# A change to a kernel

A Trainium2 kernel in Tile. Each change is traced through the code before it is run; then its result is given, and at the end why.

## The inputs

From the reference program:

~~~python
D_MODEL = 1024
BATCH = 1
SEQ = 512
DEPTH = 1
N_POOL_GROUPS = 4
POOL_GROUP_DIM = 128
POOL_WIDTH = N_POOL_GROUPS * POOL_GROUP_DIM
POOL_WINDOWS = (2, 4, 8, 16)
ATT_HEADS = 4
ATT_QK_DIM = 64
ATT_V_DIM = 2 * ATT_QK_DIM
ATT_QK_WIDTH = ATT_HEADS * 2 * ATT_QK_DIM
ATT_WIDTH = ATT_HEADS * ATT_V_DIM
Q_BLOCK = 128
REC_HEADS = 4
REC_K_DIM = 128
REC_V_DIM = 128
REC_K_WIDTH = REC_HEADS * REC_K_DIM
REC_WIDTH = REC_HEADS * REC_V_DIM
REC_CHUNK = 64
N_BRANCHES = 3
FFN_HIDDEN = ((math.ceil(8 * D_MODEL / 3) + 255) // 256) * 256
NORM_EPS = 1e-6
IN_SIZES = (
    POOL_WIDTH,
    ATT_QK_WIDTH, ATT_QK_WIDTH, ATT_WIDTH,
    REC_K_WIDTH, REC_K_WIDTH, REC_K_WIDTH,
    REC_WIDTH, REC_WIDTH,
    N_BRANCHES * D_MODEL,
)
IN_COLS = (POOL_WIDTH + 2 * ATT_QK_WIDTH + ATT_WIDTH + 3 * REC_K_WIDTH
           + 2 * REC_WIDTH + N_BRANCHES * D_MODEL)
kernel_name = "hybrid_pool_diffattn_hgrn2_encoder"
_drawn_inputs = setup_inputs
def setup_inputs(seed: int = 0) -> dict:
    key = jax.random.key(seed)
    ks = jax.random.split(key, 21)
    f32 = jnp.float32
    nrm = lambda k, shape: jax.random.normal(k, shape, f32)
    return {
        "x": nrm(ks[0], (BATCH, SEQ, D_MODEL)),
        "norm1_g": 1.0 + 0.02 * nrm(ks[1], (DEPTH, D_MODEL)),
        "w_in": nrm(ks[2], (DEPTH, D_MODEL, IN_COLS)) * D_MODEL ** -0.5,
        "pool_w": nrm(ks[3], (DEPTH, N_POOL_GROUPS, POOL_GROUP_DIM, POOL_GROUP_DIM)) * POOL_GROUP_DIM ** -0.5,
        "pool_scale": 1.0 + 0.1 * nrm(ks[4], (DEPTH, POOL_WIDTH)),
        "lam_q1": 0.1 * nrm(ks[5], (DEPTH, ATT_QK_DIM)),
        "lam_k1": 0.1 * nrm(ks[6], (DEPTH, ATT_QK_DIM)),
        "lam_q2": 0.1 * nrm(ks[7], (DEPTH, ATT_QK_DIM)),
        "lam_k2": 0.1 * nrm(ks[8], (DEPTH, ATT_QK_DIM)),
        "diff_norm_g": 1.0 + 0.02 * nrm(ks[9], (DEPTH, ATT_V_DIM)),
        "hgrn_lb": 0.5 * nrm(ks[10], (2, DEPTH, REC_K_WIDTH)),
        "hgrn_norm_g": 1.0 + 0.02 * nrm(ks[11], (DEPTH, REC_V_DIM)),
        "w_up_pool": nrm(ks[12], (DEPTH, POOL_WIDTH, D_MODEL)) * POOL_WIDTH ** -0.5,
        "w_up_attn": nrm(ks[13], (DEPTH, ATT_WIDTH, D_MODEL)) * ATT_WIDTH ** -0.5,
        "w_up_rec": nrm(ks[14], (DEPTH, REC_WIDTH, D_MODEL)) * REC_WIDTH ** -0.5,
        "w_out": nrm(ks[15], (DEPTH, D_MODEL, D_MODEL)) * D_MODEL ** -0.5,
        "norm2_g": 1.0 + 0.02 * nrm(ks[16], (DEPTH, D_MODEL)),
        "w_ffn_in": nrm(ks[17], (DEPTH, D_MODEL, 2 * FFN_HIDDEN)) * D_MODEL ** -0.5,
        "w_ffn_out": nrm(ks[18], (DEPTH, FFN_HIDDEN, D_MODEL)) * FFN_HIDDEN ** -0.5,
        "final_norm_g": 1.0 + 0.02 * nrm(ks[19], (D_MODEL,)),
    }
def setup_inputs(seed=0):
    import zlib
    import numpy as np
    out = dict(_drawn_inputs(seed))
    spreads = {}
    factors = {'lam_q1': 64.0,
     'lam_k2': 3.634,
     'diff_norm_g': 6.507,
     'hgrn_norm_g': 22.987,
     'norm2_g': 4.542,
     'final_norm_g': 8.061,
     'pool_scale': 3.42}
    for name, (base, spread) in spreads.items():
        noise = np.random.default_rng([zlib.crc32(name.encode()), seed]).standard_normal(out[name].shape)
        drawn = base * np.exp(spread * noise) if base else spread * noise
        out[name] = __import__('jax').numpy.asarray(drawn.astype(out[name].dtype))
    for name, factor in factors.items():
        out[name] = (out[name] * factor).astype(out[name].dtype)
    return out
~~~

## The kernel

This version passes the check below. Parts that the changes do not touch are left out, as marked.

~~~python
from contextlib import ExitStack, contextmanager
from itertools import islice
import numpy as np
import concourse.bass as bass
import concourse.tile as tile
from concourse import mybir
from concourse.masks import make_identity
from concourse._compat import with_exitstack
F32 = mybir.dt.float32
F32R = mybir.dt.float32r
U8 = mybir.dt.uint8
AF = mybir.ActivationFunctionType
ALU = mybir.AluOpType
PSUM = bass.MemoryType.PSUM
P = 128
S = 512
D = 1024
NB = S // P
KT = D // P
# ... lines 20 to 27 left out
def strided(t, offset, dims):
    return bass.AP(tensor=t.tensor, offset=t.offset + offset, ap=[list(t.ap[0])] + [list(d) for d in dims])
# ... lines 30 to 65 left out
def encoder_kernel(ctx: ExitStack, tc: tile.TileContext, x, norm1_g, w_in, pool_w, pool_scale,
# ... lines 67 to 74 left out
    def mm(out_, lhsT, rhs, start, stop, chain=False):
# ... lines 76 to 80 left out
        pipe.t += max(0.107, n * 0.0004167 + 0.002) if rhs.dtype == F32R else max(0.216, n * 0.001667 + 0.004)
    def transpose(out_, in_, idn):
        tc.keep_in_program_order(nc.tensor.transpose(out_, in_, idn))
        pipe.t += 0.108
    def pad(where, nbytes, name):
        where.tile([P, nbytes // 4], F32, name=name, bufs=1)
    pad(ctx.enter_context(pool("top", side="right")), 192, "top")
    const = ctx.enter_context(pool("const"))
    wraw = ctx.enter_context(pool("wraw", 2))
    wsp = ctx.enter_context(pool("wsp", 3))
    small = ctx.enter_context(pool("small", 5))
    psum = ctx.enter_context(pool("psum", 3, space=PSUM))
    def bank(name, shape=(P, 512)):
        return psum.tile(list(shape), F32, name=name, bufs=2 if name == "tp" else 3)
    x2d = x[0]
    xblk = x2d.rearrange("(b p) d -> b p d", p=P)
    warm = const.tile([P, 1], F32, name="warm")
    nc.vector.memset(warm, 0.0)
    warmed = nc.scalar.activation(out=warm, in_=warm, func=AF.Exp).ins
    ident = const.tile([P, P], F32, name="ident")
    make_identity(nc, ident)
    fixed = const.tile([P, 2], F32, name="fixed")
    onesD, minus1 = fixed[:, 0:1], fixed[:, 1:2]
    nc.vector.memset(onesD, 1.0 / P)
    nc.vector.memset(minus1, -1.0)
    mhalf = const.tile([P, 8], F32, name="mhalf")
    nc.vector.memset(mhalf, -0.5)
    masks = const.tile([P, len(LEVELS), P], U8, name="masks")
    vcol = const.tile([P, 14], F32, name="vcol")
    gain_a = const.tile([P, 1], F32, name="gain_a")
    lb = const.tile([P, 8], F32, name="lb")
    om = const.tile([P, 8], F32, name="om")
    nlam = const.tile([P, 1], F32, name="nlam")
    pscale = vcol[:, 0:4]
    gain_r = vcol[:, 13:14]
    def pow_mhalf(dst, src):
        return nc.gpsimd.tensor_tensor(out=dst, in0=src, in1=mhalf[:, :src.shape[1]], op=ALU.pow).ins
    def rsqrt_eps(dst, mean):
        ms = small.tile([P, 8], F32, name="ms")[:, :mean.shape[1]]
        eng = nc.vector if mean.space == PSUM else nc.gpsimd
        eng.tensor_scalar(out=ms, in0=mean, scalar1=1.0, scalar2=EPS, op0=ALU.mult, op1=ALU.add)
        return pow_mhalf(dst, ms)
    LAST, FF = {}, {}
    class Chunk:
        def __init__(self, src, a, b, where=None):
            self.src, self.a, self.b, self.raw, self.left, self.where = src, a, b, None, 0, where
        def ready(self):
            return self.where is None or self.where in LAST
        def load(self):
            self.raw = (LAST[self.where] if self.where else wraw).tile([P, self.a, self.b], F32, name="raw")
            return nc.sync.dma_start(out=self.raw, in_=self.src).ins
    class Part:
        def __init__(self, chunk, view, a, b, wpool=None, skip=0):
            self.chunk, self.view, self.a, self.b, self.wpool, self.skip = chunk, view, a, b, wpool, skip
            chunk.left += 1
        def ready(self):
            return True
        def split(self):
            self.hi, self.lo = split_w(self.view(self.chunk.raw), self.a, self.b, self.wpool, self.skip)
            self.chunk.left -= 1
    def split_w(view, a, b, wpool=None, skip=0):
# ... lines 142 to 148 stand in the diff
        def __init__(self):
            self.jobs, self.chunks, self.parts = [], [], []
            self.i = self.c = self.p = 0
            self.held = 0
            self.loaded = None
        limit = 3
        def add(self, parts, body):
            self.jobs.append((parts, body))
            for p in parts:
                if p not in self.parts:
                    self.parts.append(p)
                if p.chunk not in self.chunks:
                    self.chunks.append(p.chunk)
        def pump(self, need=()):
            while True:
                live = [c for c in self.chunks[:self.c] if c.left and not c.where]
                if self.c < len(self.chunks) and len(live) < 2 and self.chunks[self.c].ready():
                    with tc.issue_after(self.loaded) if self.loaded else ExitStack():
                        self.loaded = self.chunks[self.c].load()
                    self.c += 1
                    continue
                if self.p < len(self.parts):
                    p = self.parts[self.p]
                    if p.ready() and p.chunk.raw is not None and (p in need or p.wpool or self.held < self.limit):
                        p.split()
                        self.held += 0 if p.wpool else 1
                        self.p += 1
                        continue
                return
        def stream(self, n):
            for parts, body in islice(self.jobs, self.i, self.i + n):
                self.i += 1
                self.pump(parts)
                yield from body(*parts)
                later = [p for ps, _ in self.jobs[self.i:self.i + 1] for p in ps]
                self.held -= sum(1 for p in parts if p not in later and not p.wpool)
                self.pump()
    jobs = Jobs()
    class PairChunk:
        def __init__(self, src1, src2):
            self.srcs, self.raw, self.left = (src1, src2), None, 0
            self.where = None
        def ready(self):
            return self.where is None or self.where in LAST
        def load(self):
            self.raw = (LAST[self.where] if self.where else wraw).tile([P, 2, KT, P], F32, name="raw")
            self.sums = None
            for c, src in enumerate(self.srcs):
                last = nc.sync.dma_start(out=self.raw[:, c], in_=src).ins
            return last
        def add(self, where=None, after=((), ())):
            half = KT // 2 * P
            sums = self.sums = (LAST["ws"].tile([P, 4, half], F32, name="sums", bufs=1)
                                if where is None else FF["hid0"][:, where:where + 4, :])
            w11, w12 = strided(self.raw, 0, [[1, half]]), strided(self.raw, half, [[1, half]])
            with behind(after[0]):
                nc.vector.tensor_tensor(out=strided(sums, 0, [[2 * half, 2], [1, half]]),
                                        in0=strided(self.raw, 0, [[3 * half, 2], [1, half]]),
                                        in1=strided(self.raw, 2 * half, [[0, 2], [1, half]]), op=ALU.add)
            with behind(after[1]):
# ... lines 209 to 211 left out
    def behind(after):
        with ExitStack() as st:
            for i in after:
                st.enter_context(tc.issue_after(i))
            yield
    class PairPart:
# ... lines 218 to 221 left out
        def ready(self):
            after = self.chunk.after[self.which]
            return (after is None or after in FF) and (self.which in (0, 3) or "ws" in LAST)
        def split(self):
            y1 = FF.get("y1", ()) if self.which == 1 else ()
            with behind(FF.get(self.chunk.after[self.which], ()) + y1):
                self.sums_and_split()
        def sums_and_split(self):
            k = KT // 2
            if self.which in (1, 2):
                if self.chunk.sums is None:
                    self.chunk.add()
                view = self.chunk.sums[:, 2:4] if self.which == 1 else self.chunk.sums[:, 0:2]
                hi = LAST["ws"].tile([P, 2, k * P], F32R, name="shi")
                nc.scalar.copy(out=hi, in_=view)
                lo = LAST["ws"].tile([P, 2, k * P], F32R, name="slo")
                on_dve = nc.vector.tensor_tensor(out=lo, in0=view, in1=hi.bitcast(F32), op=ALU.subtract).ins
                FF.setdefault(f"s12_{self.chunk.name}", (on_dve,))
# ... lines 240 to 247 left out
    def pair_parts(name, src1, src2, after=(None,) * 4, skip=0):
        ch = PairChunk(src1, src2)
        ch.name = name
        ch.after = after
        return [PairPart(ch, i, skip) for i in range(4)]
    def product(ps, part, n, r, start):
        terms = [(part.hi, r[0]), (part.hi, r[1]), (part.lo, r[0])]
        for i, (w, m) in enumerate(terms):
            for k in range(KT // 2):
                mm(ps, w[:, n, k, :], m[:, k, :], start and i == 0 and k == 0,
# ... lines 258 to 260 left out
    class Forms:
        def __init__(self, hT):
            h, t = KT // 2, S // 2
            blocks = {n: tuple(x[:, a * h:a * h + h, b * t:b * t + t] for x in hT)
                      for n, a, b in (("r11", 0, 0), ("r12", 0, 1), ("r21", 1, 0), ("r22", 1, 1))}
            self.__dict__.update(blocks)
        def make(self, pool_, full, v):
# ... lines 268 to 276 left out
            def dve(form, **kw):
                with tc.issue_after(last[0]) if last[0] else ExitStack():
                    last[0] = form(**kw).ins
            def done(i):
                on_act = nc.scalar.copy(out=hi[:, i], in_=v[i]).ins
                setattr(self, order[i], (hi[:, i], lo[:, i]))
                dve(tt, out=lo[:, i], in0=v[i], in1=hi[:, i].bitcast(F32), op=ALU.subtract)
                return on_act, last[0]
            tt, stt = nc.vector.tensor_tensor, nc.vector.scalar_tensor_tensor
            for c in (slice(0, P), slice(P, t)):
                r11, r12, r22, v0, v1, v2 = (x[:, :, c] for x in (f["r11"], f["r12"], f["r22"], *v[:3]))
                dve(tt, out=v0, in0=r22, in1=r12, op=ALU.subtract)
                last[0] = LAST["hT_lo"] if c.start == 0 else last[0]
# ... lines 290 to 296 left out
    class SplitForms(Forms):
        def stream(self, pool_, work):
# ... lines 299 to 308 left out
            def parts(i, n, v):
                nc.scalar.copy(out=hi[:, i], in_=v)
# ... lines 311 to 323 left out
            yield step
            stt(out=n2, in0=d, scalar=-1.0, in1=n2, op0=ALU.mult, op1=ALU.subtract)
            yield step
            parts(1, "n2", n2)
            yield step
            n4 = total("r21")
            yield step
            parts(0, "d", d)
            yield step
            stt(out=n4, in0=n2, scalar=-1.0, in1=n4, op0=ALU.mult, op1=ALU.subtract)
            yield step
            parts(3, "n4", n4)
    def col_parts(w, nk, c0, ncols, step=None):
        v = w.rearrange("(kt p) c -> p kt c", p=P)
        step = step or 2048 // nk
        per = 1024 // nk
        for c in range(c0, c0 + ncols, step):
            n = min(step, c0 + ncols - c)
            ch = Chunk(v[:, :, c:c + n], nk, n)
            for j in range(0, n, per):
                yield Part(ch, lambda raw, j=j: raw[:, :, j:j + per], nk, per)
    def row_parts(w, kt0, nk, c0, wpool=None):
        v = w.rearrange("(kt p) c -> p kt c", p=P)
        for k in range(kt0, kt0 + nk, 4):
            n = min(4, kt0 + nk - k)
            ch = Chunk(v[:, k:k + n, c0:c0 + 512], n, 512)
            for j in range(0, n, 2):
                yield Part(ch, lambda raw, j=j: raw[:, j:j + 2, :], 2, 512, wpool)
    def quarter_parts(w, c0, n, where=None, skip=0):
        v = w.rearrange("(kt p) c -> p kt c", p=P)
        for c in range(0, n, 256):
            ch = Chunk(v[:, :, c0 + c:c0 + c + 256], KT, 256, where if c else None)
            yield slice(c, c + 256), [Part(ch, lambda raw, j=j: raw[:, j:j + 4, :], 4, 256, None, skip)
                                       for j in (0, 4)]
    def cols_mm(ps, part, r, nk, sub=0, lo_col=0, n=512, r_lo_last=False):
        c = slice(lo_col, lo_col + n)
        ws = slice(sub * P, sub * P + P)
        terms = [(part.hi, r[0]), (part.hi, r[1]), (part.lo, r[0])]
        if r_lo_last:
            terms[1:] = terms[:0:-1]
        for i, (w, m) in enumerate(terms):
            for k in range(nk):
                mm(ps[:, c], w[:, k, ws], m[:, k, c], i == 0 and k == 0, i == 2 and k == nk - 1)
                if k % 2:
                    yield
    def rows_mm(ps, a, bs, parts, per, ks=range(KT)):
        terms = [(a[0], "hi"), (a[1], "hi"), (a[0], "lo")]
        for i, (l, j) in enumerate(terms):
            for k in ks:
                mm(ps, l[:, k, bs], getattr(parts[k // per], j)[:, k % per, :],
                   i == 0 and k == 0, i == 2 and k == KT - 1)
                if k % 2:
                    yield
    def norm_rows(src, g_b, work, after=None):
        sq = work.tile([P, D], F32, name="hrow")
        ss = small.tile([P, 1], F32, name="ss")
        with tc.issue_after(after) if after is not None else ExitStack():
            on_act = nc.scalar.activation(out=sq, in_=src, func=AF.Square, scale=D ** -0.5, accum_out=ss).ins
        rstd = small.tile([P, 1], F32, name="rstd")
        rsqrt_eps(rstd, ss)
# ... lines 384 to 390 stand in the diff
        hi, lo = hT
        pt = bank(where, (P, 4, P))
        for j in range(4):
            c = half * 4 + j
            transpose(pt[:, j, :], h[:, c * P:(c + 1) * P], ident)
        ks = slice(half * 4, half * 4 + 4)
        bs = slice(b * P, (b + 1) * P)
        on_act = nc.scalar.copy(out=hi[:, ks, bs], in_=pt).ins
        if full is not None:
            nc.scalar.copy(out=full[:, ks, bs], in_=pt)
        with tc.issue_after(after) if after is not None else ExitStack():
            LAST["hT_lo"] = nc.vector.tensor_tensor(out=lo[:, ks, bs], in0=pt, in1=hi[:, ks, bs].bitcast(F32),
                                                    op=ALU.subtract).ins
        LAST["hT_hi"] = on_act
        return on_act
    stA = ExitStack()
    hTp = stA.enter_context(pool("hTp"))
    gp = stA.enter_context(pool("gp", 4))
    GATE = {}
    stY = ExitStack()
    def y_arena(stack, name):
        return stack.enter_context(pool(name, side="right")).tile([P, 4160], F32R, name="y_arena")
    def y_views(arena):
        return tuple(arena[:, i * 2048:i * 2048 + 2048].rearrange("p (h t) -> p h t", h=4) for i in range(2))
    yr = y_arena(stY, "yr")
    hT = (hTp.tile([P, KT, S], F32R, name="hT_hi"), hTp.tile([P, KT, S], F32R, name="hT_lo"))
    w_in2 = w_in[0]
    w_cols = w_in2.rearrange("(kt p) c -> p kt c", p=P)
    st0 = ExitStack()
    xp = st0.enter_context(pool("xp", 4))
    xw = st0.enter_context(pool("xw", 3))
    xg = st0.enter_context(pool("xg"))
    xraw = st0.enter_context(pool("xraw", 3))
    g_b = xg.tile([P, D], F32, name="g1b")
    vecs = xg.tile([14, P], F32, name="vecs")
    g_rows = xg.tile([KT, P], F32, name="g1r")
    with tc.issue_after(warmed):
        nc.scalar.dma_start(out=g_rows, in_=norm1_g.rearrange("o (k p) -> (o k) p", p=P))
    xt, first_raw = [], []
    held = None
    for b in range(NB):
        t = xp.tile([P, D], F32, name="xin")
        if b == 2:
            nc.gpsimd.tensor_copy(out=t[:, 0:1], in_=xt[0][:, 0:1])
        with tc.issue_after(held) if held is not None else ExitStack():
            held = nc.sync.dma_start(out=t, in_=xblk[b]).ins
        xt.append(t)
        if b >= 1:
            c = OFF[("rq", "rf", "rb")[b - 1]]
            t = xraw.tile([P, KT, P], F32, name="raw0")
            with tc.issue_after(held):
                held = nc.sync.dma_start(out=t, in_=w_cols[:, :, c:c + P]).ins
            first_raw.append(t)
    nc.sync.dma_start(out=vecs[0:4, :], in_=pool_scale.rearrange("o (g p) -> (o g) p", p=P))
    nc.sync.dma_start(out=vecs[4:12, :], in_=hgrn_lb.rearrange("d o (h p) -> (d o h) p", p=P))
    nc.sync.dma_start(out=vecs[12:13, :], in_=diff_norm_g)
    nc.sync.dma_start(out=vecs[13:14, :], in_=hgrn_norm_g)
    lam4 = xg.tile([P, 4, 64], F32, name="lam4")
    for i, l in enumerate((lam_q1, lam_k1, lam_q2, lam_k2)):
        nc.sync.dma_start(out=lam4[:, i, :], in_=l.broadcast_to([P, 64]))
    maskf = xg.tile([P, len(LEVELS), P], F32, name="maskf")
    nc.sync.dma_start(out=maskf, in_=c_masks)
    def busy(n):
        ps = bank("mm")
        for _ in range(n):
            mm(ps[:, 0:P], ident, ident, True, True)
# ... lines 457 to 471 stand in the diff
    for _ in range(11):
        mm(ps[:, 0:256], probe[:, 32:32 + P], probe[:, 0:256], True, True)
    class First:
        wpool = None
    first = []
    def first_split(after, lo_after=None):
        f = First()
# ... lines 479 to 496 stand in the diff
        transpose(vt[:, 0:14], vecs, ident[0:14, 0:14])
        nc.vector.tensor_copy(out=vcol, in_=vt[:, 0:14])
        nc.vector.tensor_scalar(out=gain_a, in0=vcol[:, 12:13], scalar1=1.0 - (0.8 - 0.6), scalar2=None, op0=ALU.mult)
        raw_lb = vcol[:, 4:12]
        sm = xg.tile([P, 8], F32, name="sm")
        rs = xg.tile([P, 8], F32, name="rs")
        nc.vector.tensor_tensor(out=sm, in0=raw_lb, in1=raw_lb, op=ALU.subtract)
        nc.scalar.activation(out=sm, in_=sm, func=AF.Exp)
        nc.vector.reciprocal(out=rs, in_=sm)
        nc.vector.tensor_tensor(out=sm, in0=sm, in1=rs, op=ALU.mult)
        nc.vector.tensor_tensor(out=lb, in0=sm, in1=sm, op=ALU.subtract)
        nc.vector.tensor_scalar(out=om, in0=lb, scalar1=-1.0, scalar2=1.0, op0=ALU.mult, op1=ALU.add)
        lsum = xg.tile([P, 2], F32, name="lsum")
        ltmp = xg.tile([P, 64], F32, name="ltmp")
        for i in range(2):
            nc.vector.tensor_tensor_reduce(out=ltmp, in0=lam4[:, 2 * i, :], in1=lam4[:, 2 * i + 1, :], scale=1.0,
                                           scalar=0.0, op0=ALU.mult, op1=ALU.add, accum_out=lsum[:, i:i + 1])
        nc.scalar.activation(out=lsum, in_=lsum, func=AF.Exp)
        nc.vector.tensor_tensor(out=nlam, in0=lsum[:, 1:2], in1=lsum[:, 0:1], op=ALU.subtract)
        nc.vector.tensor_scalar(out=nlam, in0=nlam, scalar1=0.8 - 0.6, scalar2=None, op0=ALU.subtract)
# ... lines 517 to 526 stand in the diff
    st0.close()
    def head_norm(o_ps, tmp, gain, r0=None, bufs=2, slack=0.0):
        og = tmp.tile([P, S], F32, name="og", bufs=bufs)
        sq = tmp.tile([P, S], F32, name="sqo", bufs=bufs)
        nc.scalar.activation(out=sq, in_=o_ps, func=AF.Square)
        nc.scalar.activation(out=og, in_=o_ps, func=AF.Copy, scale=gain)
        yield ("w", 1.3, slack)
        sp = bank("tp")
        for b in range(NB):
            mm(sp[:, b:b + 1], sq[:, b * P:(b + 1) * P], onesD, True, True)
        r = small.tile([P, NB], F32, name="rso")
        if r0 is None:
            rsqrt_eps(r, sp[:, 0:NB])
        else:
            m = small.tile([P, NB], F32, name="mo")
            nc.vector.tensor_tensor(out=m, in0=sp[:, 0:NB], in1=r0, op=ALU.mult)
            nc.vector.tensor_tensor(out=m, in0=m, in1=r0, op=ALU.mult)
            nc.vector.tensor_scalar(out=m, in0=m, scalar1=EPS, scalar2=None, op0=ALU.add)
            pow_mhalf(r, m)
            nc.vector.tensor_tensor(out=r, in0=r, in1=r0, op=ALU.mult)
        yield ("w", 3.55, slack)
        rb = bank("tp")
        for b in range(NB):
            transpose(rb[:, b * P:(b + 1) * P], r[:, b:b + 1].to_broadcast([P, P]), ident)
        return og, rb
    def new_y(yp):
        return yp.tile([P, 4, S], F32R, name="y_hi"), yp.tile([P, 4, S], F32R, name="y_lo")
    class Merged:
        def __init__(self):
            self.halves = []
        def grow(self, pool_):
            self.halves.append(pool_.tile([P, 4, S], F32, name="merged"))
        def __getitem__(self, at):
            p, k, c = at
            return self.halves[k // 4][p, k % 4, c]
    merged = Merged()
    gate_sb = {}
    PAD = 8
    def gate_tile():
        return gp.tile([P, S + 2 * PAD], F32, name="gate")
    def gate_job(idx, dt, extra=None, after=None):
        def body(part):
            if after:
                yield ("e", after, 0.0)
            ps = bank("mm")
            yield from cols_mm(ps, part, hT, KT)
            sg = GATE[extra].tile([P, S], F32, name="gate2") if extra else gate_tile()[:, 0:S]
            nc.scalar.activation(out=sg, in_=ps, func=AF.Sigmoid)
            gate_sb[idx, dt] = sg
        return body
    def gate_pair_bodies(idx, dt):
        c = {}
        def sigmoid(out_, in_, scale=1.0):
            nc.scalar.activation(out=out_, in_=in_, func=AF.Sigmoid, scale=scale)
        def first(part):
            f = LAST["gforms"]
            c["x"], c["zy"] = bank("mm")[:, 0:256], bank("rc")
            c["a"], c["b"] = (gate_tile()[:, 0:S] for _ in range(2))
            gate_sb[idx, dt], gate_sb[idx, dt + 1] = c["a"], c["b"]
            yield from product(c["x"], part, 0, f.r11, True)
            nc.scalar.copy(out=c["a"][:, 0:256], in_=c["x"])
            yield from product(c["zy"][:, 0:256], part, 1, f.r21, True)
        def second(part):
            f = LAST["gforms"]
            c["y"] = c["zy"][:, 256:]
            yield from product(c["x"], part, 1, f.n2, False)
            nc.scalar.copy(out=c["a"][:, 256:], in_=c["x"])
            yield from product(c["y"], part, 0, f.n1, True)
            FF["y1"] = (nc.scalar.copy(out=c["b"][:, 256:], in_=c["y"]).ins,)
        def third(part):
            f = LAST["gforms"]
# ... lines 598 to 601 left out
        def fourth(part):
            sigmoid(c["b"][:, 256:], c["b"][:, 256:], -1.0)
            sigmoid(c["a"], c["a"])
            yield from product(c["x"], part, 0, LAST["gforms"].n4, False)
            sigmoid(c["b"][:, 0:256], c["x"], -1.0)
        return first, second, third, fourth
    def up_job(idx, dt, y, first, last_hl):
        def body(part):
            ps = bank("mm")
            yield from cols_mm(ps, part, y(), 4, dt % 2)
            if part.skip and dt % 2:
                mm(bank("tp"), part.lo[:, 3, P:2 * P], y()[0][:, 3, :], True, True)
# ... lines 614 to 620 left out
            if last_hl:
                hi, lo = last_hl()
                nc.scalar.copy(out=hi[:, dt, :], in_=total)
# ... lines 624 to 626 left out
    class Branch:
# ... lines 628 to 631 left out
        def add_gates(self, dts, extra=None, after=None):
            for dt in dts:
                jobs.add([next(self.gates)], gate_job(self.idx, dt, extra, after))
# ... lines 635 to 671 left out
    def first_front_job():
        front_tiles(0)
        for i in range(3):
            yield from cols_mm(ps0[i], first[i], hT, KT, 0, 256, 256)
            front_evac(0, i, ps0[i])
        mark("F0")
    def front_job(h, i):
        def body(part):
# ... lines 680 to 683 left out
            ps = bank("mm")
            yield from cols_mm(ps, part, hT, KT)
# ... lines 686 to 689 left out
    def values_job(cs, evac, last):
        def body(*parts):
            for b in range(NB):
                ps = bank("mm")[:, 0:256]
                yield from rows_mm(ps, hT, slice(b * P, (b + 1) * P), parts, 4)
                evac(b, cs, ps)
# ... lines 696 to 698 left out
    def v_rec_evac(b, cs, ps):
        nc.scalar.copy(out=v_rec[:, b, cs], in_=ps)
    def rec_gate_job(h):
        def body(part):
            ps = bank("mm")
            yield from cols_mm(ps, part, hT, KT)
# ... lines 705 to 710 left out
    def rec_scan(h):
# ... lines 712 to 722 left out
        def key_copy(n):
            kc = rh.tile([P, S], F32, name="kc", bufs=3)
            nc.scalar.copy(out=strided(kc, 0, [[2 * n, S // (2 * n)], [n, 2], [1, n]]),
# ... lines 726 to 730 left out
        ps = bank("rc", (P, NB, P))
        for b in range(NB):
            bs = slice(b * P, (b + 1) * P)
            mm(ps[:, b, :], kd[:, bs], q[:, bs], True, True)
        nc.scalar.copy(out=pt, in_=ps)
# ... lines 736 to 738 left out
        while n < P:
            nb2 = S // (2 * n)
            ps = bank("rc", (P, NB, P))
            for b in range(NB):
                ks = kc[:, b * P:(b + 1) * P]
                qs = strided(kq, b * P, [[2 * n, P // (2 * n)], [S + n, 2], [1, n]])
                mm(ps[:, b, :], ks, qs, True, True)
# ... lines 746 to 767 left out
        for d in range(2):
            ps = bank(("rc", "tp")[d], (P, NB, P))
            for j in range(3):
                b = j + d
                transpose(ps[:, j, :], kq[:, 2 + d, b * P:(b + 1) * P], ident)
            nc.scalar.copy(out=kT[:, 3 * d:3 * d + 3, :], in_=ps[:, 0:3, :])
# ... lines 774 to 778 left out
        for d in range(2):
            ps = bank(("rc", "tp")[d], (P, NB, P))
            order = (0, 1, 2) if d == 0 else (2, 1, 0)
            for j in order:
                mm(ps[:, j, :], kT[:, 3 * d + j, :], vs[j + d], True, True)
            for prev, j in zip((None,) + order, order):
                own = st[:, 3 * d + j, :]
                if prev is None:
                    nc.scalar.copy(out=own, in_=ps[:, j, :])
# ... lines 788 to 792 left out
        ps = bank("rc")
        for b in range(NB):
            o = ps[:, b * P:(b + 1) * P]
            mm(o, vs[b], pt[:, b, :], True, False)
            for d in range(2):
                if 0 <= b - 1 + 2 * d < NB:
                    j = b - 1 if d == 0 else b
                    mm(o, st[:, 3 * d + j, :], kq[:, 1 - d, b * P:(b + 1) * P], False, b == (0 if d else 3) or d == 1)
# ... lines 801 to 805 left out
        nc.scalar.copy(out=y_rec[0][:, h, :], in_=og)
# ... lines 807 to 809 left out
    vparts = list(quarter_parts(w_in2, OFF["ri"], 512, None, 192))
# ... lines 811 to 816 left out
    jobs.jobs.append((first, lambda *_: first_front_job()))
# ... lines 818 to 820 left out
    for i, (cs, parts) in enumerate(vparts):
        jobs.add(parts, values_job(cs, v_rec_evac, "V" if i else None))
# ... lines 823 to 830 left out
    def first_query_job(part):
        ATT["aq0"] = bank("mm")
        yield from cols_mm(ATT["aq0"], part, hT, KT)
    jobs.add([next(cols["aq"])], first_query_job)
    n_rec = len(jobs.jobs)
    def att_front_job(h, what):
        top, bot = slice(0, 64), slice(64, 128)
        def body(part=None):
# ... lines 839 to 845 left out
            else:
                ps = bank("mm")
                yield from cols_mm(ps, part, hT, KT)
# ... lines 849 to 854 left out
            for n, l, own, other in (("k0", "l0", top, bot), ("k1", "l1", bot, top)):
                nc.scalar.copy(out=t[n][own, :], in_=ps[own, :])
                nc.scalar.copy(out=t[n][other, :], in_=ps[own, :])
                nc.vector.tensor_tensor(out=t[l][own, :], in0=ps[own, :], in1=t[n][own, :].bitcast(F32),
                                        op=ALU.subtract)
                nc.scalar.copy(out=t[l][other, :], in_=t[l][own, :].bitcast(F32))
            mark(f"AF{h}")
        return body
    def v_att_evac(b, cs, ps):
        vh, vl = ATT["v"]
        nc.scalar.copy(out=vh[:, b, cs], in_=ps)
        nc.vector.tensor_tensor(out=vl[:, b, cs], in0=ps, in1=vh[:, b, cs].bitcast(F32), op=ALU.subtract)
    def att_head(h):
# ... lines 868 to 877 left out
        def scores(i):
# ... lines 879 to 881 left out
            for c in range(2):
                ps = bank("rc")
                mm(ps, t[f"q{c}"][:, bs], t[f"k{c}"], True, False)
                mm(ps, t[f"q{c}"][:, bs], t[f"l{c}"], False, True)
# ... lines 886 to 890 left out
                ex.append(s)
# ... lines 892 to 898 left out
        def turn(i):
            bs = slice(i * P, (i + 1) * P)
            p = probs.pop(i)
            pt = bank("tp", (P, NB, P))
            for k in range(NB):
                transpose(pt[:, k, :], p[:, k * P:(k + 1) * P], ident)
            nc.scalar.copy(out=aT[0][:, :, bs], in_=pt)
# ... lines 906 to 921 left out
        ps = bank("rc")
        es = slice(h * P, (h + 1) * P)
        terms = [(vh, aT[0]), (vl, aT[0]), (vh, aT[1])]
        for i, (a, r) in enumerate(terms):
            for k in range(NB):
                mm(ps, a[:, k, es], r[:, k, :], i == 0 and k == 0, i == 2 and k == NB - 1)
# ... lines 928 to 932 left out
        nc.scalar.copy(out=y_attn[0][:, h, :], in_=og)
# ... lines 934 to 940 left out
    aparts = list(quarter_parts(w_in2, OFF["av"], 512, None, 192))
    for i, (cs, parts) in enumerate(aparts):
        jobs.add(parts, values_job(cs, v_att_evac, "VA" if i else None))
# ... lines 944 to 946 left out
    POOL = {}
    def pool_job(g):
        def body(part):
            ps = bank("mm")
            yield from cols_mm(ps, part, hT, KT)
# ... lines 952 to 954 left out
            nc.scalar.copy(out=u[:, PAD:PAD + S], in_=ps)
# ... lines 956 to 965 left out
    def pool_windows():
        stt = nc.vector.scalar_tensor_tensor
        for g, win in enumerate(WINDOWS):
# ... lines 969 to 983 left out
            stt(out=ends, in0=ends, scalar=float(win), in1=POOL["rc"][:, g], op0=ALU.mult, op1=ALU.mult)
# ... lines 985 to 988 left out
    def pool_mix():
        w, whi, wlo = POOL["w"], POOL["whi"], POOL["wlo"]
        nc.scalar.copy(out=whi, in_=w)
        nc.vector.tensor_tensor(out=wlo, in0=w, in1=whi.bitcast(F32), op=ALU.subtract)
        for g in range(4):
# ... lines 994 to 996 left out
            nc.scalar.copy(out=hi, in_=d)
            nc.vector.tensor_tensor(out=lo, in0=d, in1=hi.bitcast(F32), op=ALU.subtract)
            yield ("w", 2.6)
            ps = bank("rc")
            for i, (w_, r) in enumerate(((whi, hi), (whi, lo), (wlo, hi))):
                mm(ps, w_[:, g, :], r, i == 0, i == 2)
# ... lines 1003 to 1014 left out
    br_att = Branch(1, lambda: ATT["y"], w_up_attn, last_hl=lambda: LAST["m"])
# ... lines 1016 to 1024 left out
    OUT = {}
    def out_quarter_job(cs, first):
        def body(*parts):
            m, x2 = LAST["m"], LAST["x2"]
            pss = {}
            for b in range(3 if first else 0):
                pss[b] = bank("mm")[:, 0:256]
                yield from rows_mm(pss[b], m, slice(b * P, (b + 1) * P), parts, 4, range(KT - 2))
            for b in range(NB):
                ps = pss.get(b)
                if ps is None:
                    ps = bank("mm")[:, 0:256]
                yield from rows_mm(ps, m, slice(b * P, (b + 1) * P), parts, 4, range(KT - 2 if b in pss else 0, KT))
                nc.vector.tensor_tensor(out=x2[:, b, cs], in0=x2[:, b, cs], in1=ps, op=ALU.add)
        return body
    def out_last_job():
        def body(*parts):
            done = []
            for b in range(NB):
                ps = bank("mm")
                yield from rows_mm(ps, LAST["m"], slice(b * P, (b + 1) * P), parts, 2)
                x2 = LAST["x2"]
                nc.vector.tensor_tensor(out=x2[:, b, 512:], in0=x2[:, b, 512:], in1=ps, op=ALU.add)
                if b == 0:
                    wlo = (LAST["wlo"],)
                    pairs[1][1].chunk.add(4, (wlo, wlo))
                OUT[b], rows, _ = norm_rows(x2[:, b, :], OUT["g"], OUT["w"])
                mark(f"N{b}")
                if b < 2:
                    done.append((rows,))
# ... lines 1055 to 1057 left out
    def norm2_stream():
        for b in range(NB):
            yield ("e", f"N{b}", 4.2)
            h = OUT.pop(b)
            rows_T(h, OUT["hT"], b, 0, full=OUT["full"])
            rows_T(h, OUT["hT"], b, 1, full=OUT["full"])
            mark(f"H{b}")
    for cs, parts in quarter_parts(w_out[0], 0, 512, "wx"):
        jobs.add(parts, out_quarter_job(cs, cs.start == 0))
    class Late:
        def tile(self, *a, **k):
            return LAST["wp"].tile(*a, **k)
    out_parts = list(row_parts(w_out[0], 0, KT, 512, Late()))
# ... lines 1071 to 1081 left out
    def ffn_start_job(p1, u0, g0):
        yield ("e", "H1", 1.3)
        yield from pair_bodies[1][0](p1)
        FF["first"] = [bank("mm"), bank("rc")]
        yield from cols_mm(FF["first"][0], g0, OUT["hT"], KT, 0, 0, 256)
        yield ("e", "H3", 1.3)
        yield from cols_mm(FF["first"][0], g0, OUT["hT"], KT, 0, 256, 256, True)
        yield from cols_mm(FF["first"][1], u0, OUT["hT"], KT)
# ... lines 1090 to 1101 left out
    def unread(part):
        w = part.hi.rearrange("p n k c -> p (n k c)")
        for skip in (0, 16):
            mm(bank("tp"), w[:, 0:P], w[:, skip:skip + 512], True, True)
    def ffn_pair_bodies(j):
        c = {}
        def first(part):
            f = FF["forms"]
            c["x"], c["zy"] = bank("mm")[:, 0:256], bank("rc")
            c["u"] = FF["u"].tile([P, S], F32, name="u")
            yield from product(c["x"], part, 0, f.r11, True)
            nc.scalar.copy(out=c["u"][:, 0:256], in_=c["x"])
# ... lines 1114 to 1116 left out
        def second(part):
# ... lines 1118 to 1123 left out
            for n, _ in enumerate(product(c["x"], part, 1, f.n2, False)):
# ... lines 1125 to 1127 left out
            nc.scalar.copy(out=c["u"][:, 256:], in_=c["x"])
            yield from product(y, part, 0, f.n1, True)
            FF["y1"] = (nc.scalar.copy(out=c["g"], in_=y).ins,)
        def third(part):
# ... lines 1132 to 1134 left out
            on_dve = nc.vector.tensor_tensor(out=c["g"], in0=c["x"], in1=c["g"], op=ALU.add).ins
            if j == 1:
                FF["g1"] = (on_dve,)
# ... lines 1138 to 1150 left out
    after = {1: (None, None, "forms_mid", "forms_mid"), 2: ("g1",) * 4, 3: ("s12_2",) * 4}
    pairs = {j: pair_parts(j, *ffn_cols(j), after.get(j, (None,) * 4)) for j in range(1, FT)}
# ... lines 1153 to 1166 left out
    def hid_split(i):
        if i in hid_parts or i > LAST_JOB:
            return
        hi, lo = (LAST["ws"].tile([P, 2, S], F32R, name=n) for n in ("shi", "slo"))
        j = PLAIN[i][0]
        view = FF["hid"][j // 8][:, hid_slot(j):hid_slot(j) + 2, :]
        nc.scalar.copy(out=hi, in_=view)
        nc.vector.tensor_tensor(out=lo, in0=view, in1=hi.bitcast(F32), op=ALU.subtract)
        hid_parts[i] = hi, lo
    def out_cols(b, c0, w):
        return LAST["x2"][:, b, c0:c0 + w]
# ... lines 1178 to 1180 left out
    def out_sums(b, c0, w, col, out_=None):
# ... lines 1182 to 1184 left out
        sq = nc.scalar.activation(out=junk[:, 0:w], in_=x, func=AF.Square, scale=D ** -0.5,
                                  accum_out=FF["stats"][:, col:col + 1]).ins
# ... lines 1187 to 1191 left out
    def out_rstd(b, n):
        st = [FF["stats"][:, 4 * b + i:4 * b + i + 1] for i in range(n)]
        ms = small.tile([P, 1], F32, name="ss2")
        if n == 2:
            on_dve = nc.vector.tensor_tensor(out=ms, in0=st[0], in1=st[1], op=ALU.add).ins
        else:
            on_dve = nc.vector.scalar_tensor_tensor(out=ms, in0=st[1], scalar=st[0], in1=st[2],
                                                    op0=ALU.add, op1=ALU.add).ins
        rstd = small.tile([P, 1], F32, name="rstd")
        pow_mhalf(rstd, ms)
        return rstd, on_dve
    def out_store(b, rstd, src=None):
        a, c = out_cols(b, 512, 512), out_cols(b, 0, 512)
        nc.scalar.activation(out=a, in_=a, func=AF.Copy, scale=rstd)
        nc.scalar.dma_start(out=outb[b][:, 512:], in_=a)
        nc.vector.tensor_scalar(out=c, in0=c if src is None else src, scalar1=rstd, scalar2=None, op0=ALU.mult)
# ... lines 1208 to 1210 left out
    def sv_load(name, k, h):
# ... lines 1212 to 1214 left out
        with tc.issue_after(jobs.loaded):
            jobs.loaded = nc.sync.dma_start(out=SV["A"][name], in_=wo[:, k:k + NS, h * 512:h * 512 + 512]).ins
# ... lines 1217 to 1224 left out
    for j in (B_LOW, B_HIGH):
        b_rows.append(Rows(wo[:, j:j + 2, :], 2, D))
        b_rows[-1].row, b_rows[-1].left = j, 1
    def sv_left(g, n):
        v, nt = SV[g][n], NT[g]
        if g == "B":
            hi, lo = (wsp.tile([P, 1088], F32R, name=m)[:, 0:512].rearrange("p (a b) -> p a b", a=nt)
                      for m in ("whi", "wlo"))
            nc.scalar.copy(out=hi, in_=v)
# ... lines 1234 to 1236 left out
    def sv_right(g, n):
        v = SV[g][n]
        if g == "B":
            hi, lo = (LAST["ws"].tile([P, 2, S], F32R, name=m) for m in ("shi", "slo"))
            nc.scalar.copy(out=hi, in_=v)
            nc.vector.tensor_tensor(out=lo, in0=v, in1=hi.bitcast(F32), op=ALU.subtract)
            return hi, lo
        t = OUT["hT"][0 if n in ("r11", "n1", "r22", "n4") else 1]
        for ks in (slice(0, 2), slice(2, 4)):
            hi, lo = t[:, 0:4, :][:, ks, :], t[:, 4:8, :][:, ks, :]
            nc.scalar.copy(out=hi, in_=v[:, ks, :])
# ... lines 1248 to 1270 left out
    def sv_d_n1(g):
        v = SV[g]
        v["d"] = LAST["ws"].tile([P, NS, 512], F32, name="sums", bufs=1) if g == "A" else FF["hid"][2][:, 6:8, :]
# ... lines 1274 to 1310 left out
    def plain_job(i):
        def body(*parts):
            if i == 0:
                names = ("mm", "rc", "mm", "rc", "tp", "tp", "mm", "rc")
                FF["acc"] = {o: bank(n) for o, n in zip(ORDER, names)}
# ... lines 1316 to 1318 left out
            for n, (b, h) in enumerate(ORDER):
                acc, bs = FF["acc"][b, h], slice(b * P, (b + 1) * P)
                for kk in range(2):
                    for m, (a, j) in enumerate([(0, "hi"), (1, "hi"), (0, "lo")]):
                        mm(acc, t[a][:, kk, bs], getattr(parts[h], j)[:, kk, :], (i, kk, m) == (0, 0, 0),
# ... lines 1324 to 1330 left out
    def sv_product(ps, n, i, start, stop, cols=slice(0, 512)):
        bs = slice(i * P, (i + 1) * P)
        terms = [(g, a, j) for g in ("A", "B") for a, j in ((0, 0), (1, 0), (0, 1))]
        for m, (g, a, j) in enumerate(terms):
            for k in range(NT[g]):
                mm(ps, LEFT[n, g][a][:, k, bs], RIGHT[n, g][j][:, k, cols], start and (m, k) == (0, 0),
                   stop and m == len(terms) - 1 and k == NT[g] - 1, True)
    def seven_job():
        acc = FF["acc"]
        x = [bank("mm"), bank("rc")]
        y = [bank("mm"), bank("rc")]
# ... lines 1342 to 1405 left out
        late, _ = out_rstd(2, 2)
        yield
        own = bank("tp")
        src = FF["u"].tile([P, S], F32, name="u")
# ... lines 1410 to 1413 left out
        with behind((out_sums(3, 0, 256, 1, src[:, first]),)):
# ... lines 1415 to 1417 left out
        out_sums(3, 256, 256, 2, src[:, second])
        out_store(3, out_rstd(3, 3)[0], src)
        yield
    for i, (j, _) in enumerate(PLAIN):
# ... lines 1422 to 1424 left out
    jobs.jobs.append(((), seven_job))
# ... lines 1426 to 1429 left out
    with ExitStack() as st:
# ... lines 1431 to 1435 left out
        POOL["rc"] = st.enter_context(pool("prc")).tile([P, 4, 2, 8], F32, name="rcnt")
        rc = c_rcnt.rearrange("o g t -> o (g t)").broadcast_to([P, 4 * S]).rearrange("p (g t) -> p g t", g=4)
        for i in range(2):
            nc.sync.dma_start(out=POOL["rc"][:, :, i, :], in_=rc[:, :, i * (S - 8):i * (S - 8) + 8])
# ... lines 1440 to 1448 left out
    LAST["gforms"] = SplitForms(hT)
    fm = stG.enter_context(pool("gforms"))
    with ExitStack() as st:
# ... lines 1452 to 1455 left out
        POOL["whi"], POOL["wlo"] = (pp.tile([P, 4, P], F32R, name=n) for n in ("pwhi", "pwlo"))
        nc.sync.dma_start(out=POOL["w"], in_=pool_w[0].rearrange("g c d -> c g d"))
        forms = LAST["gforms"].stream(fm, st.enter_context(pool("gwork", 3)))
        pipe.run([pool_mix(), forms, jobs.stream(n_forms - n_att)])
    pad(fm, 64, "ws_a")
    LAST["ws"] = stG.enter_context(pool("gws", 2))
    LAST["m"] = tuple(t[:, 16:4112].rearrange("p (k t) -> p k t", k=KT) for t in (yp, yr))
    pipe.run([jobs.stream(n_gates - n_forms)])
    stG.close()
    del LAST["ws"]
    pad(stM.enter_context(pool("m_a", side="right")), 192, "m_a")
    LAST["wp"] = stM.enter_context(pool("wop", 4, side="right"))
    LAST["wx"] = stA.enter_context(pool("wx"))
    pipe.run([jobs.stream(n_last - n_gates)])
    stA.close()
    LAST["x2"] = ctx.enter_context(pool("x2p")).tile([P, NB, D], F32, name="x2")
    nc.sync.dma_start(out=LAST["x2"], in_=x2d.rearrange("(b p) d -> p b d", p=P))
    h2p = ctx.enter_context(pool("h2p"))
    pad(h2p, 192, "h2_a")
    OUT["hT"] = (h2p.tile([P, KT, S], F32R, name="h2_hi"), h2p.tile([P, KT, S], F32R, name="h2_lo"))
# ... lines 1476 to 1482 left out
    with ExitStack() as st:
# ... lines 1484 to 1486 left out
        FF["forms"] = Forms(OUT["hT"])
# ... lines 1488 to 1492 left out
    LAST["ws"] = ctx.enter_context(pool("wss", 2))
# ... lines 1494 to 1508 left out
def _shape_constants():
# ... lines 1510 to 1516 left out
    rc = []
    for w in WINDOWS:
        lo = np.clip(t - w // 2, 0, S - 1)
        hi = np.clip(t + w // 2 - 1, 0, S - 1)
        rc.append(1.0 / (hi - lo + 1))
    return {"c_masks": masks.astype(np.float32), "c_dist": dist.astype(np.float32),
            "c_rcnt": np.stack(rc)[None].astype(np.float32)}
def kernel(**inputs):
# ... lines 1525 to 1533 left out
    for name, a in given.items():
        arrays[f"in_{name}_dram"] = a
        args.append(nc.dram_tensor(f"in_{name}_dram", a.shape, _mybir.dt.from_np(a.dtype), kind="ExternalInput").ap())
    for i, (shape, dtype) in enumerate(_OUTS):
        dt = _mybir.dt.from_np(_np.dtype(dtype))
        args.append(nc.dram_tensor(f"out_{i}_dram", shape, dt, kind="ExternalOutput").ap())
# ... lines 1540 to 1544 left out
~~~

## The check

Each version is built for the chip and then run in the instruction-level simulator with its race detector on. The run must end, and the outputs must be finite and agree with the reference within bounds. A version can fail by a data race, a semaphore race, a deadlock, NaN or inf, wrong values, a read of memory that it has not written, or a refusal by the build. The simulator fills memory that was never written with NaN and refuses most reads of bytes that still belong to an earlier tile. Tile gives a tile its slot at its first write; tiles of one tag take their slots in the order in which the code first writes them, while other ready work may be reordered; a deadlock over slots is found when the kernel is built.

## Change 1, to the kernel above

~~~diff
--- before.py
+++ after.py
@@ -142,7 +142,7 @@
         n, k = a * b, skip // 4
         hi, lo = ((wpool or wsp).tile([P, n if wpool else 1088], F32R, name=name)[:, k:k + n]
                   .rearrange("p (a b) -> p a b", a=a) for name in ("whi", "wlo"))
-        nc.scalar.copy(out=hi, in_=view)
+        LAST["whi"] = nc.scalar.copy(out=hi, in_=view).ins
         LAST["wlo"] = nc.vector.tensor_tensor(out=lo, in0=view, in1=hi.bitcast(F32), op=ALU.subtract).ins
         return hi, lo
     class Jobs:
@@ -384,7 +384,8 @@
         h = work.tile([P, D], F32, name="hrow")
         for half in range(2):
             cs = slice(half * 512, half * 512 + 512)
-            on_dve = nc.vector.scalar_tensor_tensor(out=h[:, cs], in0=src[:, cs], scalar=rstd, in1=g_b[:, cs],
+            g = g_b[half] if isinstance(g_b, list) else g_b[:, cs]
+            on_dve = nc.vector.scalar_tensor_tensor(out=h[:, cs], in0=src[:, cs], scalar=rstd, in1=g,
                                                     op0=ALU.mult, op1=ALU.mult).ins
         return h, on_dve, on_act
     def rows_T(h, hT, b, half, after=None, where="tp", full=None):
@@ -457,15 +458,20 @@
     busy(6)
     gt = bank("tp")
     transpose(gt[:, 0:KT], g_rows, ident[0:KT, 0:KT])
-    busy(1)
+    ps = bank("mm")
+    for _ in range(2):
+        transpose(ps[:, 0:P], ident, ident)
     g_cols = xg.tile([P, KT], F32, name="g1c")
     nc.vector.tensor_copy(out=g_cols, in_=gt[:, 0:KT])
+    g_ps = []
     for half in range(2):
         gt = bank("rc", (P, 4, P))
         for j in range(4):
             transpose(gt[:, j, :], g_cols[:, half * 4 + j:half * 4 + j + 1].to_broadcast([P, P]), ident)
-        (nc.scalar.copy if half else nc.vector.tensor_copy)(
-            out=g_b[:, half * 512:half * 512 + 512], in_=gt.rearrange("p a b -> p (a b)"))
+        g_ps.append(gt.rearrange("p a b -> p (a b)"))
+    def gain_copy(half, after):
+        with tc.issue_after(after):
+            return nc.scalar.copy(out=g_b[:, half * 512:half * 512 + 512], in_=g_ps[half]).ins
     probe = xg.tile([P, 1024], F32R, name="probe")
     nc.scalar.copy(out=probe, in_=ident.rearrange("p (o c) -> p o c", o=1).to_broadcast([P, 8, P]))
     ps = bank("mm")
@@ -479,18 +485,21 @@
         with behind((after,) if lo_after is None else (after, lo_after)):
             f.hi, f.lo = split_w(first_raw[len(first)], KT, P, None, 64)
         first.append(f)
-    h01 = [norm_rows(xt[b], g_b, xw) for b in range(2)]
+    h01 = [norm_rows(xt[b], g_ps, xw) for b in range(2)]
+    gain_copy(0, h01[1][2])
     on_act = []
     for b in range(2):
-        where = ("tp", "rc")[b]
+        where = (("tp", "tp"), ("rc", "mm"))[b]
         after = h01[1][1] if b == 0 else LAST["wlo"]
-        rows_T(h01[b][0], hT, b, 0, after, where)
-        on_act.append(rows_T(h01[b][0], hT, b, 1, after, where))
+        rows_T(h01[b][0], hT, b, 0, after, where[0])
+        on_act.append(rows_T(h01[b][0], hT, b, 1, after, where[1]))
         if b == 0:
             first_split(h01[1][2], LAST["hT_lo"])
-    h23 = [norm_rows(xt[b], g_b, xw, on_act[1])[0] for b in range(2, 4)]
     first_split(on_act[1])
-    first_split(on_act[1])
+    gain_copy(1, LAST["whi"])
+    h23 = [norm_rows(xt[b], g_b, xw, LAST["whi"]) for b in (2, 3)]
+    first_split(h23[1][2], h23[1][1])
+    h23 = [h[0] for h in h23]
     jobs.held = 3
     def small_vectors():
         vt = bank("tp")
@@ -517,10 +526,10 @@
     ps0 = [bank("mm") for _ in range(3)]
     for i in range(3):
         for n, _ in enumerate(cols_mm(ps0[i], first[i], hT, KT, 0, 0, 256, i == 0)):
-            if (i, n) in ((1, 5), (2, 5)):
+            if (i, n) in ((1, 11), (2, 3)):
                 b = 1 + i
-                rows_T(h23[b - 2], hT, b, 0)
-                rows_T(h23[b - 2], hT, b, 1)
+                rows_T(h23[b - 2], hT, b, 0, None, ("tp", "rc")[b - 2])
+                rows_T(h23[b - 2], hT, b, 1, None, ("tp", "rc")[b - 2])
     with tc.issue_after(LAST["hT_lo"]):
         small_vectors()
         nc.vector.tensor_copy(out=masks, in_=maskf)
~~~

### Trace

1. Inventory, in diff order.
 - `split_w`: the ACT copy into `hi` is recorded as `LAST["whi"]`.
 - `norm_rows`: the gain operand is `g_b[half]` for a list, otherwise the old slice.
 - Setup: `busy(1)` becomes one `mm` bank with two transposes of `ident`. The two `rc` banks of broadcast gain stay live in `g_ps`. `gain_copy` puts them into `g_b` later, on ACT, behind a given instruction.
 - Start of the norms: `h01` reads `g_ps`, and `gain_copy(0, ...)` follows. `rows_T` uses tags `tp`,`tp` for block 0 and `rc`,`mm` for block 1. The second split, `gain_copy(1, ...)`, `h23` and the third split are reordered.
 - `ps0` loop: the transposes of blocks 2 and 3 move to (1,11) and (2,3), with tags `tp` and `rc`.

2. Does each new name exist before its first read? `LAST, FF = {}, {}` stands above `split_w`. `gain_copy(1, LAST["whi"])` follows `first_split(on_act[1])`, which has just called `split_w`; the value is an ACT instruction, the same engine as the copy. `h01[1][2]` is `on_act` from the three-value return `h, on_dve, on_act`. `h23[1][1]` is `on_dve` and `h23[1][2]` is `on_act`, read before `h23 = [h[0] for h in h23]`. The later `h23[b - 2]` therefore sees plain tiles. The tests on keys of `LAST` use "wx", "ws" and the like, so a "whi" key disturbs none that is printed.

3. Is the operand in PSUM legal? `scalar_tensor_tensor` on VectorE takes `in0=src[:, cs]` from SBUF, `scalar=rstd` from SBUF and `in1=g` from PSUM. The Trainium skill's PSUM page allows one tensor input from PSUM on VectorE and reads zeros for a second; there is only one here. `g_ps[half]` is [128, 512] fp32, exactly one bank, and matches `h[:, cs]`. GpSimd touches only `ms` and `rstd`, because `mean.space` is SBUF for `ss`. The other printed caller passes `OUT["g"]`, whose creation is left out; nothing printed makes it a list.

4. Can two engines meet on a gain bank? PE writes it, DVE reads it twice (h0 and h1), then ACT reads it in `gain_copy`. The skill's PSUM page counts a read against a read on one bank × quadrant as a collision. Tile tracks a same-bank pair of two engines within one tensor and serializes it, and `gain_copy(0, ...)` is traced after both `h01` reads. `gain_copy(1, ...)` comes later still. The suspicion closes on that tracking, since the NoSync edge alone orders only ACT.

5. Who writes `g_b` before `h23` reads it? Half 0 is columns 0 to 511 and half 1 columns 512 to 1023, from the two `gain_copy` calls. Both are traced above the `h23` line, so the DVE reads have an ordinary read-after-write dependency on them. All 1024 columns are covered.

6. PSUM slots, tag by tag, in first-write order.
 - `tp` has 2 slots: #0 gain columns; #1 and #2 block 0; #3 and #4 block 2; #5 `vt`. #2 takes the slot of #0, free after the `g_cols` copy. #3 and #4 wait for the evacuations of block 0. Block 0's DVE evacuation is behind `h01[1][1]`, which needs the gain transposes on PE, issued earlier.
 - `rc` has 3: #0 and #1 gain, #2 block 1 half 0, #3 and #4 block 3. #3 needs `gain_copy(0)`, or an evacuated #2; #4 needs one more of these slots.
 - `mm` has 3: #0 `busy(6)`, #1 the two transposes, #2 probe, #3 block 1 half 1, #4 to #6 `ps0`. #3 reuses #0, which only PE accessed; #6 needs the slot of #3, released by the block 1 evacuations.

 The (P, 4, P) fp32 tile in tag `mm` is 2 KiB per partition, one bank.

7. Can those waits close a cycle? Block 1's DVE evacuation is behind `LAST["wlo"]`, the low part of `first[0]`, itself behind block 0's `hT_lo`. Neither needs anything later on PE. `gain_copy(1)` needs h1 on DVE and the ACT split of `first[1]`, which is behind `on_act[1]`, the block 1 copy. That needs block 1's transposes, which used `rc` #2 and `mm` #3, free without `gain_copy(1)`. The chain points backwards throughout.

8. The `hrow` tag has 3 slots. Order: sq0, h0, sq1, h1, sq2, h2, sq3, h3. h1 takes the slot of sq0, which is only written. sq2 takes the slot of sq1; h2 then takes h0's slot, released by block 0's transposes; sq3 and h3 use the slots of sq2 and h1. h2, sq3 and h3 fit together in three slots, so h3 need not wait for block 2's transposes. This matters because the third split now waits for h3 and sq3, and `first[2]` is needed at i = 2. Block 2's transposes at (1,11) need only h2. Block 3's at (2,3) need h3, already a predecessor of `first[2]`. No cycle arises.

9. Do the new loop positions fire? `cols_mm` with nk = 8 yields at odd k: four per term, twelve in all, numbers 0 to 11. (1,11) is the last yield of i = 1 and (2,3) the last of the first term of i = 2. `b = 1 + i` gives 2 and 3, each once with two halves. Matmuls in this loop read only columns 0 to 255, blocks 0 and 1, written before. `first_front_job` reads columns 256 to 511 later, by when both blocks are written.

10. Accumulation under interleaving: block 3's transposes go to `rc`, another bank than `ps0[2]`, so `first_mm` there does not clear the bits of the open group. Block 2's go to `tp`. The two added transposes write an unread bank; `ident` is ready from `make_identity`.

11. `wsp` has 3 slots and the three firsts use one `whi` and one `wlo` each, as `first_raw` has three entries. The third split's edges go to one ACT and one DVE instruction, both traced earlier.

12. Weighing: the riskiest new access is ACT's `gain_copy` reading a bank that DVE also reads; Tile's bank-level dependency closes it. The delayed third split closes on the `hrow` count. The unseen lines give no fault. The forecast is that the version passes.

Verdict before the run: it passes the check (chance of passing: 88 in 100).

### Result

The version passed the check.

## Why change 1 passed

A near version read memory that it had not written, or went out of bounds:

~~~text
RuntimeError: Attempt to read data for sbuf tensor g1b_117 (id: 19) accessed memory that's uninitialized
~~~

From that version to this one:

~~~diff
--- before.py
+++ after.py
@@ -497,6 +497,6 @@
             first_split(h01[1][2], LAST["hT_lo"])
     first_split(on_act[1])
-    h23 = [norm_rows(xt[2], g_b, xw, LAST["whi"])]
-    h23.append(norm_rows(xt[3], g_b, xw, gain_copy(1, h23[0][2])))
+    gain_copy(1, LAST["whi"])
+    h23 = [norm_rows(xt[b], g_b, xw, LAST["whi"]) for b in (2, 3)]
     first_split(h23[1][2], h23[1][1])
     h23 = [h[0] for h in h23]
~~~

The riskiest spot is `g_b`. Its two halves are no longer filled in the setup loop but by `gain_copy`, placed among the norms. `norm_rows` reads both halves for every block: `for half in range(2)`, with `in1=g`.

Blocks 0 and 1 are given `g_ps`, so they read the gain from the two PSUM banks. Blocks 2 and 3 are given `g_b`. Half 0 is filled by `gain_copy(0, h01[1][2])`, and half 1 by `gain_copy(1, LAST["whi"])`, which stands above the `h23` line. Tile derives the DVE reads' dependency on those ACT writes from this code order.

The near version called `norm_rows(xt[2], g_b, ...)` first, and `gain_copy(1, h23[0][2])` only as an argument of the call for `xt[3]`. Block 2's read of columns 512 to 1023 thus had no earlier writer. The message names `g1b_117`, the tile with `name="g1b"`, as uninitialized; it does not name the instruction, which is likely that read.

The rule comes from the code's order and Tile's dependency tracking: a read traced before its write does not wait for it. The message confirms the unwritten bytes.

In the kernel before the change, both copies stood in the setup loop above all norms.

On a chip. No chip run of this version is shown, and a pass in the simulator leaves that open.

The trace in hindsight. Step 5 decided it: it names both `gain_copy` calls, the columns each covers and their place above the `h23` line, which is exactly the order the near version broke. Step 12 ranked the ACT and DVE reads of one gain bank as the riskiest access; the neighbouring failure shows the order in step 5 was at least as fragile.

One sentence of step 3 is false, without consequence: GpSimd touches not only `ms` and `rstd` but also reads `ss` (the `in0=mean` of `rsqrt_eps`) and `mhalf`, all of them in SBUF. The recounts agree: 12 yields per `cols_mm` with nk = 8, three slots each in `rc`, `mm`, `wsp` and `xw`, two in `tp`, three entries in `first_raw`.

Step 3 rested on the left-out creation of `OUT["g"]`; the pass settles that, and the slot cycles doubted in steps 6 to 8, which would have been found when the kernel was built.

To carry over. When a change moves the fill of a tile from setup to a later copy, check for each reader that the copy of every part it reads stands earlier in the code, including copies called inside an argument.
